# A change to a kernel

A Trainium2 kernel in Tile for eight cores. Each change is traced through the code before it is run; then its result is given, and at the end why.

## The inputs

From the reference program:

~~~python
D_MODEL = 2048
BATCH = 1
SEQ = 256
DEPTH = 1
HEAD_DIM = 64
SWA_Q_HEADS = D_MODEL // (2 * HEAD_DIM)
SWA_KV_HEADS = max(1, SWA_Q_HEADS // 8)
SWA_GROUP = SWA_Q_HEADS // SWA_KV_HEADS
SWA_WINDOW = 128
SWA_BLOCK = 128
MOBA_HEADS = D_MODEL // (2 * HEAD_DIM)
MOBA_BLOCK = 256
MOBA_TOPK = 3
MOBA_Q_CHUNK = 32
N_HEADS = SWA_Q_HEADS + MOBA_HEADS
D_SWA = SWA_Q_HEADS * HEAD_DIM
D_SWA_KV = SWA_KV_HEADS * HEAD_DIM
D_MOBA = MOBA_HEADS * HEAD_DIM
D_MIX = D_SWA + D_MOBA
D_QKV = D_SWA + 2 * D_SWA_KV + 3 * D_MOBA
SPLIT_POINTS = [D_SWA, D_SWA + D_SWA_KV, D_SWA + 2 * D_SWA_KV,
                D_SWA + 2 * D_SWA_KV + D_MOBA, D_SWA + 2 * D_SWA_KV + 2 * D_MOBA]
REL_BUCKETS = 32
REL_MAX_DISTANCE = 2048
N_GROUPS = 4
EXPERTS_PER_GROUP = 8
N_EXPERTS = N_GROUPS * EXPERTS_PER_GROUP
D_EXPERT = 512
EXPERT_TOPK = 2
EPS = 1e-6
NEG = -1e30
SCALE = 1.0 / math.sqrt(HEAD_DIM)
kernel_name = 'hybrid_swa_sink_moba_hmoe_adaln'
_drawn_inputs = setup_float32
def setup_float32(seed: int = 0) -> dict:
    key = jax.random.key(0)
    ks = jax.random.split(key, 20)
    def nrm(k, shape, scale):
        return jax.random.normal(k, shape, jnp.float32) * scale
    d = D_MODEL
    return {
        'x': nrm(ks[0], (BATCH, SEQ, d), 1.0),
        'c': nrm(ks[1], (BATCH, d), 1.0),
        'rel_bias': nrm(ks[2], (REL_BUCKETS, N_HEADS), 0.5),
        'w_ada': nrm(ks[3], (DEPTH, d, 6 * d), 0.5 * d ** -0.5),
        'b_ada': nrm(ks[4], (DEPTH, 6 * d), 0.1),
        'norm1_g': 1.0 + nrm(ks[5], (DEPTH, d), 0.02),
        'norm2_g': 1.0 + nrm(ks[6], (DEPTH, d), 0.02),
        'w_qkv': nrm(ks[7], (DEPTH, d, D_QKV), d ** -0.5),
        'attn_sinks': nrm(ks[8], (DEPTH, SWA_Q_HEADS), 0.5),
        'swa_out_g': 1.0 + nrm(ks[9], (DEPTH, D_SWA), 0.02),
        'moba_out_g': 1.0 + nrm(ks[10], (DEPTH, D_MOBA), 0.02),
        'w_o': nrm(ks[11], (DEPTH, D_MIX, d), D_MIX ** -0.5),
        'w_group': nrm(ks[12], (DEPTH, d, N_GROUPS), d ** -0.5),
        'b_group': nrm(ks[13], (DEPTH, N_GROUPS), 0.01),
        'w_expert_router': nrm(ks[14], (DEPTH, d, N_EXPERTS), d ** -0.5),
        'b_expert_router': nrm(ks[15], (DEPTH, N_EXPERTS), 0.01),
        'w_gate': nrm(ks[16], (DEPTH, N_EXPERTS, d, D_EXPERT), d ** -0.5),
        'w_up': nrm(ks[17], (DEPTH, N_EXPERTS, d, D_EXPERT), d ** -0.5),
        'w_down': nrm(ks[18], (DEPTH, N_EXPERTS, D_EXPERT, d), D_EXPERT ** -0.5),
        'final_g': 1.0 + nrm(ks[19], (d,), 0.02),
    }
def setup_float32(seed=0):
    import zlib
    import numpy as np
    out = dict(_drawn_inputs(seed))
    spreads = {}
    factors = {'norm1_g': 6.597,
     'norm2_g': 4.979,
     'attn_sinks': 8.0,
     'swa_out_g': 8.0,
     'moba_out_g': 8.0,
     'b_group': 8.0,
     'b_expert_router': 27.238,
     'final_g': 8.372}
    for name, (base, spread) in spreads.items():
        noise = np.random.default_rng([zlib.crc32(name.encode()), seed]).standard_normal(out[name].shape)
        drawn = base * np.exp(spread * noise) if base else spread * noise
        out[name] = __import__('jax').numpy.asarray(drawn.astype(out[name].dtype))
    for name, factor in factors.items():
        out[name] = (out[name] * factor).astype(out[name].dtype)
    return out
def setup_inputs():
    return {k: jnp.asarray(v).astype(jnp.bfloat16) for k, v in setup_float32(0).items()}
~~~

## The kernel

This version passes the check below.

~~~python
import math
import numpy as np
import ml_dtypes
from concourse import mybir
import concourse.bass as bass
from concourse.kernels.custom_comms.mesh import tile_mesh_einops_device, tile_mesh_allgather_device
F32 = mybir.dt.float32
BF = mybir.dt.bfloat16
U16 = mybir.dt.uint16
U32 = mybir.dt.uint32
ACT = mybir.ActivationFunctionType
ALU = mybir.AluOpType
AX = mybir.AxisListType
RG = [list(range(8))]
SYNC = mybir.DependencyInfo(mybir.DependencyClass.Sync, mybir.DependencyReason.DATA)
CAP = 64
NSLOT = 8
def input_shard_spec():
    C = ("core_a", "core_b", "hbm")
    return {
        "w_o": (None, None, C),
        "w_gate": (None, C, None, None),
        "w_up": (None, C, None, None),
        "w_down": (None, C, None, None),
        "w_group": (None, C, None),
        "w_expert_router": (None, C, None),
    }
def _onehot_table():
    d = 255 - np.arange(384)
    n = np.maximum(d, 0)
    nf = np.maximum(n, 1).astype(np.float32)
    large = 16 + (np.log(nf / np.float32(16)) / np.float32(math.log(2048 / 16)) * np.float32(16)).astype(np.int32)
    large = np.minimum(large, 31)
    b = np.where(n < 16, n, large)
    oh = np.zeros((2, 33, 384), np.float32)
    for t in range(2):
        ok = (d >= 0) & (d < 128) if t == 0 else d >= 0
        for i in range(384):
            oh[t, b[i] if ok[i] else 32, i] = 1.0
    return oh.astype(ml_dtypes.bfloat16)
def kernel(tc, ins, outs):
    nc = tc.nc
    pid = nc.partition_id()
    from contextlib import ExitStack
    with ExitStack() as es:
        P = es.enter_context
        cst = P(tc.sbuf_pool(name="cst", bufs=1))
        wk = P(tc.sbuf_pool(name="wk", bufs=1))
        ps = P(tc.psum_pool(name="ps", bufs=1))
        dr = P(tc.tile_pool(name="dr", bufs=1, space=bass.MemoryType.DRAM))
        def T(shape, dt=F32, name=None, pool=None, **k):
            return (pool or cst).tile(shape, dt, name=name, **k)
        def acc(name, shape=(128, 512), dt=F32):
            return ps.tile(list(shape), dt, name=name, tag="acc", bufs=6)
        def tmp(name, shape=(128, 512), dt=F32):
            return ps.tile(list(shape), dt, name=name, tag="tmp", bufs=2)
        def slot(name):
            return wk.tile([128, 8256], BF, name=name, tag="ew", bufs=NSLOT)
        bulk = []
        def load(out, in_, parts=1):
            w = out.shape[1] // parts
            for q in range(parts):
                i = nc.sync.dma_start(out=out[:, w * q : w * q + w], in_=in_[:, w * q : w * q + w])
                d = 6 if len(bulk) < 12 else 4
                if len(bulk) >= d:
                    tc.add_manual_dep(i.ins, bulk[-d].ins.name, SYNC, reason="bound the DMA queue")
                bulk.append(i)
        ET = mybir.EngineType
        P(tc.manual_schedule(engines={ET.PE, ET.DVE, ET.Activation, ET.Pool}))
        isM = pid // 4
        notM = (7 - pid) // 4
        off_q = pid * 256 + isM * 256
        off_k = (isM * 256 + isM * pid * 256 + 1024).with_bounds(min_val=1024, max_val=3072)
        off_v = (isM * 1280 + isM * pid * 256 + 1024).with_bounds(min_val=1024, max_val=4096)
        st = T([62, 128], BF, "st")
        stc = T([16, 128], BF, "stc")
        ba = ins["b_ada"][0].rearrange("(j r k p) -> r k j p", j=6, r=8, k=2)
        nc.scalar.dma_start(out=stc[:], in_=ins["c"][0].rearrange("(k p) -> k p", p=128))
        one = T([128, 1], F32, "one")
        nc.vector.memset(one[:], 1.0)
        nc.scalar.activation(one[:], one[:], ACT.Exp)
        for kk in range(2):
            nc.scalar.dma_start(out=st[48 + 6 * kk : 54 + 6 * kk, :], in_=ba[bass.ds(pid, 1), kk].rearrange("r j p -> (r j) p"))
        nc.scalar.dma_start(out=st[16:32, :], in_=ins["norm1_g"][0].rearrange("(k p) -> k p", p=128))
        tab = T([33, 4], BF, "tab")
        nc.gpsimd.memset(tab[32:33, :], -1e30)
        nc.gpsimd.dma_start(out=tab[0:32, :], in_=ins["rel_bias"][:, bass.ds(pid * 4, 4)])
        oh = T([33, 1, 384], BF, "oh")
        nc.gpsimd.dma_start(out=oh[:], in_=nc.inline_tensor(_onehot_table(), name="relpos_onehot")[:].rearrange("t b i -> b t i")[:, bass.ds(isM, 1), :])
        xs = T([128, 5280], BF, "xs", pool=wk, tag="xv")[:, 0:4096].rearrange("p (t n) -> p t n", t=2)
        for t in range(2):
            load(xs[:, t, :], ins["x"][0, 128 * t : 128 * t + 128, :])
        wav = ins["w_ada"][0].rearrange("(k p) (j n) -> p k j n", p=128, j=6)
        wa = {}
        sl_wa = slot("sl_wa01")
        xr = slot("xr")[:, 0:8192].bitcast(F32).rearrange("p (k n) -> p k n", k=16)
        sl_wb = slot("sl_wa43")
        sl_wc = slot("sl_wa25")
        sl_q1 = slot("sl_q1")
        sl_q2 = slot("sl_q2")
        hh = slot("hh")[:, 0:8192].rearrange("p (k l n) -> p k l n", k=16, l=2)
        def load_ada(j):
            sl, o = {0: (sl_wa, 0), 1: (sl_wa, 1), 4: (sl_wb, 0), 3: (sl_wb, 1), 2: (sl_wc, 0), 5: (sl_wc, 1)}[j]
            wa[j] = sl[:, 4096 * o : 4096 * o + 4096].rearrange("p (k n) -> p k n", k=16)
            load(wa[j], wav[:, :, j, bass.ds(pid * 256, 256)], 4)
        load_ada(0)
        nc.sync.dma_start(out=st[0:8, :], in_=ins["swa_out_g"][0].rearrange("(k p) -> k p", p=128))
        nc.sync.dma_start(out=st[8:16, :], in_=ins["moba_out_g"][0].rearrange("(k p) -> k p", p=128))
        nc.sync.dma_start(out=st[32:48, :], in_=ins["norm2_g"][0].rearrange("(k p) -> k p", p=128))
        nc.sync.dma_start(out=st[60:62, :], in_=ins["norm2_g"][0].rearrange("(r k p) -> r k p", r=8, p=128)[bass.ds(pid, 1)].rearrange("r k p -> (r k) p"))
        load_ada(1)
        wqv = ins["w_qkv"][0].rearrange("(k p) n -> p k n", p=128)
        wq = sl_q1[:, 0:2048].rearrange("p (k n) -> p k n", k=16)
        wk_ = sl_q1[:, 0:4096].rearrange("p (k n) -> p k n", k=16)
        load(wk_, wqv[:, :, bass.ds(off_k, 256)], 4)
        wq = sl_q1[:, 4096:8192].rearrange("p (k n) -> p k n", k=16)
        load(wq, wqv[:, :, bass.ds(off_q, 256)], 4)
        wv = sl_q2[:, 0:4096].rearrange("p (k n) -> p k n", k=16)
        wkd = sl_q2[:, 4096:8192].rearrange("p (k n) -> p k n", k=16)
        load(wv, wqv[:, :, bass.ds(off_v, 256)], 4)
        for j in (4, 3, 2, 5):
            load_ada(j)
        wo = T([128, 16, 256], BF, "wo", pool=wk, tag="wo")
        load(wo, ins["w_o"][0].rearrange("(k p) n -> p k n", p=128)[:, :, :], 4)
        def eye(name, dt, fill, base, mult, step):
            t = T([128, 128], dt, name)
            nc.gpsimd.memset(t[:], 0.0)
            nc.gpsimd.affine_select(out=t[:], in_=t[:], compare_op=ALU.not_equal, fill=fill, base=base, pattern=[[step, 128]], channel_multiplier=mult)
            return t
        idf = eye("idf", F32, 1.0, 0, 1, -1)
        idb = T([128, 128], BF, "idb")
        nc.gpsimd.tensor_copy(idb[:], idf[:])
        onf = T([128, 128], F32, "onf")
        nc.gpsimd.memset(onf[:], 1.0)
        snk = T([128, 32], BF, "snk")
        nc.gpsimd.memset(snk[:], -1e30)
        nc.gpsimd.dma_start(out=snk[:, 0:16], in_=ins["attn_sinks"][0:1, :].broadcast_to([128, 16]))
        wrb = T([128, 2, 36], BF, "wrb")
        nc.gpsimd.dma_start(out=wrb[:, :, 0:4], in_=ins["w_group"][0].rearrange("(k p) n -> p k n", p=128))
        nc.gpsimd.dma_start(out=wrb[:, :, 4:36], in_=ins["w_expert_router"][0].rearrange("(k p) n -> p k n", p=128))
        io64 = T([128, 64], F32, "io64")
        nc.gpsimd.iota(io64[:], pattern=[[1, 64]], base=0, channel_multiplier=0, allow_small_or_imprecise_dtypes=True)
        io4 = io64[:, 0:4]
        onb = T([128, 128], BF, "onb")
        nc.gpsimd.memset(onb[:], 1.0)
        jmat = eye("jmat", BF, 1.0, -127, 1, 1)
        nhalf = T([128, 4], F32, "nhalf")
        nc.gpsimd.memset(nhalf[:], -0.5)
        def rsq(name, ss, n, w):
            v = T([128, w], F32, name + "v")
            nc.vector.tensor_scalar(v[:], ss, 1.0 / n, 1e-6, op0=ALU.mult, op1=ALU.add)
            r = T([128, w], F32, name)
            nc.gpsimd.tensor_tensor(r[:], v[:], nhalf[:, 0:w], op=ALU.pow)
            return r
        pstc = tmp("pstc", (128, 1024), BF)
        nc.tensor.transpose(pstc[:, 0:16], stc[:], idb[0:16, 0:16])
        ccol = T([128, 16], F32, "ccol")
        nc.vector.tensor_copy(ccol[:], pstc[:, 0:16])
        ce = T([128, 16], F32, "ce")
        nc.scalar.activation(ce[:], ccol[:], ACT.Exp, scale=-1.0)
        nc.vector.tensor_scalar(ce[:], ce[:], 1.0, None, op0=ALU.add)
        nc.vector.reciprocal(ce[:], ce[:])
        nc.vector.tensor_tensor(ce[:], ce[:], ccol[:], op=ALU.mult)
        chl = T([128, 16, 2], BF, "chl")
        nc.vector.tensor_copy(chl[:, :, 0], ce[:])
        nc.vector.tensor_tensor(chl[:, :, 1], ce[:], chl[:, :, 0], op=ALU.subtract)
        ssx = T([128, 2], F32, "ssx")
        junk = T([128, 512], BF, "junk", pool=wk)
        jx = hh[:, 0:4, :, :].rearrange("p k l n -> p (k l n)")
        for t in range(2):
            nc.scalar.activation(jx, xs[:, t, :], ACT.Square, accum_out=ssx[:, t : t + 1])
        pxs = []
        for g in range(4):
            px = acc(f"px{g}", (128, 4, 256), BF)
            for i in range(4):
                for t in range(2):
                    nc.tensor.transpose(px[:, i, 128 * t : 128 * t + 128], xs[:, t, (4 * g + i) * 128 : (4 * g + i + 1) * 128], idb[:])
            pxs.append(px)
        pst = tmp("pst", (128, 1024), BF)
        nc.tensor.transpose(pst[:, 0:62], st[:], idb[0:62, 0:62])
        cols = T([128, 62], F32, "cols")
        nc.vector.tensor_copy(cols[:], pst[:, 0:62])
        tab8 = T([33, 4], BF, "tab8")
        nc.vector.tensor_scalar(tab8[:], tab[:], 8.0, None, op0=ALU.mult)
        r1 = rsq("r1", ssx[:], 2048.0, 2)
        dg = T([128, 2, 128], F32, "dg1")
        rbp = acc("rbp")
        for t in range(2):
            nc.vector.tensor_scalar(dg[:, t, :], idf[:], r1[:, t : t + 1], None, op0=ALU.mult)
        wrd = dr.tile([4, 384], BF, name="wrd")
        bt = T([128, 4, 384], BF, "bt")
        wr_ = T([4, 384], BF, "wrow")
        pw = tmp("pw")
        nc.tensor.matmul(pw[0:4, 0:384], tab8[:], oh[:, 0, :], start=True, stop=True)
        nc.scalar.copy(wr_[:], pw[0:4, 0:384])
        nc.gpsimd.dma_start(out=wrd[:], in_=wr_[:])
        def mod_list(parts, name, pm):
            n = len(parts)
            seq = []
            for ji, j in enumerate(parts):
                for kk in range(2):
                    c0 = 2 * (kk * n + ji)
                    for k in range(16):
                        seq.append((pm[:, c0 : c0 + 2], wa[j][:, k, kk * 128 : kk * 128 + 128], chl[:, k, :], k))
            return [lambda a=a: nc.tensor.matmul(a[0], a[1], a[2], start=(a[3] == 0), stop=(a[3] == 15)) for a in seq]
        def mod_fin(parts, name, pm):
            n = len(parts)
            m = T([128, 2, n], F32, "mod" + name)
            pmv = pm[:, 0 : 4 * n].rearrange("p (q h) -> p q h", h=2)
            mv = m[:].rearrange("p k j -> p (k j)")
            nc.vector.tensor_copy(mv, pmv[:, :, 0])
            nc.vector.tensor_tensor(mv, mv, pmv[:, :, 1], op=ALU.add)
            for kk in range(2):
                for ji, j in enumerate(parts):
                    nc.vector.tensor_tensor(m[:, kk, ji : ji + 1], m[:, kk, ji : ji + 1], cols[:, 48 + 6 * kk + j : 49 + 6 * kk + j], op=ALU.add)
            return m
        def run(seq, n=None):
            for f in seq[:n]:
                f()
            del seq[:n]
        pma = tmp("pma")
        ma_ = mod_list([0, 1], "a", pma)
        run(ma_, 40)
        for t in range(2):
            nc.tensor.matmul(rbp[:, 128 * t : 128 * t + 128], onf[:], dg[:, t, :], start=True, stop=True)
        run(ma_)
        def warm(n, lhs, rhs):
            pw_ = tmp("warm")
            w = rhs.shape[1]
            for _ in range(n):
                nc.tensor.matmul(pw_[0 : lhs.shape[1], 0:w], lhs, rhs, start=True, stop=True)
        rb = T([128, 1, 256], F32, "rb")
        nc.vector.tensor_copy(rb[:, 0, :], rbp[:, 0:256])
        def xrow(g):
            nc.vector.tensor_tensor(xr[:, 4 * g : 4 * g + 4, :], pxs[g][:], rb[:].to_broadcast([128, 4, 256]), op=ALU.mult)
        warm(9, onb[:], xs[:, 0, 0:512])
        m01 = mod_fin([0, 1], "a", pma)
        ev1 = T([128, 8, 4], F32, "ev1")
        tile_mesh_allgather_device(tc, ev1[:], m01[:].rearrange("p k j -> p (k j)"), "R p f -> S p R f", replica_groups=RG)
        base = wrd[:, :]
        nc.gpsimd.dma_start(out=bt[:, :, 128:384], in_=bass.AP(base.tensor, base.offset, [[1, 128], [384, 4], [1, 256]]))
        def kcopy(eng, j):
            o = ((isM * j + notM * (pid // 2)) * 64).with_bounds(min_val=0, max_val=192)
            eng(wkd[:, :, 64 * j : 64 * j + 64], wk_[:, :, bass.ds(o, 64)])
        kcopy(nc.scalar.copy, 0)
        kcopy(nc.scalar.copy, 1)
        xrow(0)
        xrow(1)
        xrow(2)
        ev1v = ev1[:].rearrange("p r (k j) -> p (r k) j", j=2)
        sh1 = T([128, 16], F32, "sh1")
        nc.vector.tensor_copy(sh1[:], ev1v[:, :, 0])
        a1 = T([128, 16], F32, "a1")
        nc.vector.scalar_tensor_tensor(a1[:], ev1v[:, :, 1], 1.0, cols[:, 16:32], op0=ALU.add, op1=ALU.mult)
        for k in range(16):
            if k == 3:
                xrow(3)
            sc, bi = a1[:, k : k + 1], sh1[:, k : k + 1]
            nc.scalar.activation(hh[:, k, 0, :], xr[:, k, :], ACT.Identity, bias=bi, scale=sc)
            nc.vector.tensor_scalar(xr[:, k, :], xr[:, k, :], sc, bi, op0=ALU.mult, op1=ALU.add)
            (nc.gpsimd if k % 3 else nc.vector).tensor_tensor(hh[:, k, 1, :], xr[:, k, :], hh[:, k, 0, :], op=ALU.subtract)
        kcopy(nc.scalar.copy, 2)
        kcopy(nc.scalar.copy, 3)
        nc.gpsimd.tensor_copy(bt[:, :, 0:128], bt[:, :, 256:384])
        sk8 = T([128, 4], F32, "sk8")
        nc.vector.tensor_scalar(sk8[:], snk[:, bass.ds(pid * 4, 4)], 8.0, None, op0=ALU.mult)
        skf = T([128, 4], F32, "skf")
        nc.vector.tensor_copy(skf[:], snk[:, bass.ds(pid * 4, 4)])
        gy = T([128, 2], F32, "gy")
        nc.vector.tensor_copy(gy[:], cols[:, bass.ds(pid * 2, 2)])
        wrf = T([128, 2, 36], F32, "wrf")
        nc.vector.tensor_copy(wrf[:], wrb[:])
        loc4 = T([128, 4], F32, "loc4")
        nc.vector.tensor_copy(loc4[:], io64[:, bass.ds(pid * 4, 4)])
        xo = T([128, 2, 256], F32, "xo")
        nc.vector.tensor_copy(xo[:], xs[:, :, bass.ds(pid * 256, 256)])
        id8 = T([128, 128], BF, "id8")
        nc.gpsimd.tensor_scalar(id8[:], idf[:], 0.125, None, op0=ALU.mult)
        ust = T([128, 128], BF, "ust")
        nc.gpsimd.affine_select(out=ust[:], in_=onb[:], compare_op=ALU.is_gt, fill=0.0, base=0, pattern=[[1, 128]], channel_multiplier=-1)
        bq = T([128, 4, 32], F32, "bq")
        nc.gpsimd.tensor_tensor(bq[:, 0, :], idf[:, 0:32], idf[:, 32:64], op=ALU.add)
        nc.gpsimd.tensor_tensor(bq[:, 1, :], idf[:, 64:96], idf[:, 96:128], op=ALU.add)
        nc.gpsimd.tensor_tensor(bq[:, 0, :], bq[:, 0, :], bq[:, 1, :], op=ALU.add)
        for i in range(1, 4):
            nc.gpsimd.tensor_copy(bq[:, i, :], bq[:, 0, :])
        bsum = T([128, 64], BF, "bsum")
        b16 = T([128, 16], F32, "b16")
        nc.gpsimd.memset(bsum[:], 0.0)
        nc.gpsimd.tensor_tensor(b16[:], bq[:, 0, 0:16], bq[:, 0, 16:32], op=ALU.add)
        nc.gpsimd.tensor_copy(bsum[:, 0:16], b16[:])
        nc.gpsimd.tensor_copy(bsum[:, 48:64], b16[:])
        brb = T([128, 36], BF, "brb")
        nc.gpsimd.dma_start(out=brb[:, 0:4], in_=ins["b_group"][0:1, :].broadcast_to([128, 4]))
        nc.gpsimd.dma_start(out=brb[:, 4:36], in_=ins["b_expert_router"][0:1, :].broadcast_to([128, 32]))
        fg = T([128, 512], BF, "fg")
        for q in range(4):
            nc.gpsimd.dma_start(out=fg[32 * q : 32 * q + 32, :], in_=ins["final_g"][512 * q : 512 * q + 512].unsqueeze(0).broadcast_to([32, 512]))
        rm = T([128, 4, 2], F32, "rm")
        nb = T([128, 4, 2], F32, "nb")
        den = T([128, 4, 2], F32, "den")
        rden = T([128, 4, 2, 1], F32, "rden")
        qk = [T([128, 256], F32, f"qk{i}", pool=wk, tag=f"qk{i}") for i in range(4)]
        vv = T([128, 2, 4, 64], F32, "vv", pool=wk)
        flags = lambda k, l: dict(start=(k == 0 and l == 0), stop=(k == 15 and l == 1))
        def project(outs_):
            seq = []
            for k in range(16):
                for l in range(2):
                    def f(k=k, l=l):
                        for kind, w_, o_ in outs_:
                            if kind == "T":
                                nc.tensor.matmul(o_, w_(k), hh[:, k, l, :], **flags(k, l))
                            else:
                                nc.tensor.matmul(o_, hh[:, k, l, 128 * kind : 128 * kind + 128], w_(k), **flags(k, l))
                    seq.append(f)
            return seq
        def scores(g):
            q_, k_ = qk[2 * g], qk[2 * g + 1]
            Ss = [acc(f"S{2 * g + i}") for i in range(2)]
            for i in range(2):
                h, S = 2 * g + i, Ss[i]
                nc.tensor.matmul(S[:, 0:384], jmat[:], bt[:, h, :], start=True, stop=False)
            for i in range(2):
                S, pr = Ss[i], slice(64 * i, 64 * i + 64)
                nc.tensor.matmul(S[:, 0:128], q_[pr, 0:128], k_[pr, 0:128], start=False, stop=False)
                nc.tensor.matmul(S[:, 128:384], q_[pr, 128:256], k_[pr, :], start=False, stop=True)
            return Ss
        def softmax(h, S):
            nc.vector.tensor_reduce(rm[:, h, 0:1], S[:, 0:128], axis=AX.X, op=ALU.max)
            nc.vector.tensor_reduce(rm[:, h, 1:2], S[:, 128:384], axis=AX.X, op=ALU.max)
            nc.vector.tensor_scalar(nb[:, h, :], rm[:, h, :], sk8[:, h : h + 1], -0.125, op0=ALU.max, op1=ALU.mult)
            pe = T([128, 384], F32, "pe", pool=wk, tag="sA", bufs=2)
            nc.scalar.activation(pe[:, 0:128], S[:, 0:128], ACT.Exp, bias=nb[:, h, 0:1], scale=0.125, accum_out=den[:, h, 0:1])
            nc.scalar.activation(pe[:, 128:384], S[:, 128:384], ACT.Exp, bias=nb[:, h, 1:2], scale=0.125, accum_out=den[:, h, 1:2])
            es_ = T([128, 2], F32, f"es{h}")
            nc.scalar.activation(es_[:], nb[:, h, :], ACT.Exp, bias=skf[:, h : h + 1])
            return pe, es_
        def rdens(g, es2):
            for i in range(2):
                nc.vector.tensor_tensor(den[:, 2 * g + i, :], den[:, 2 * g + i, :], es2[i][:], op=ALU.add)
            hs = slice(2 * g, 2 * g + 2)
            nc.vector.reciprocal(rden[:, hs, :, 0], den[:, hs, :])
        def transp(pes, t):
            nb_ = t + 1
            pt = tmp(f"pt{t}")
            for i in range(2):
                for b in range(nb_):
                    o = (nb_ * i + b) * 128
                    nc.tensor.transpose(pt[:, o : o + 128], pes[i][:, 128 * (t + b) : 128 * (t + b) + 128], idf[:])
            ptS = T([128, 512], F32, f"ptS{t}", pool=wk, tag="sB", bufs=2)
            if t:
                nc.scalar.copy(ptS[:, 0:256], pt[:, 0:256])
                nc.vector.tensor_copy(ptS[:, 256:512], pt[:, 256:512])
            else:
                nc.vector.tensor_copy(ptS[:, 0:256], pt[:, 0:256])
            return ptS
        def values(g, ptS, t, py):
            for i in range(2):
                for b in range(t + 1):
                    o = ((t + 1) * i + b) * 128
                    nc.tensor.matmul(py[:, i, :], ptS[:, o : o + 128], vv[:, b, 2 * g + i, :], start=(b == 0), stop=(b == t))
        evy_ = slot("evy")[:].bitcast(U16).rearrange("p (g t r f) -> p g t r f", g=2, t=2, r=8)
        evb = evy_.bitcast(BF)
        myt = [T([128, 2, 258], U16, f"my{g}") for g in range(2)]
        def y_norm(g, t, py):
            ysb = T([128, 2, 64], F32, f"ysb{t}", pool=wk, tag="op", bufs=4)
            nc.vector.tensor_tensor(ysb[:], py[:, 0:2], rden[:, 2 * g : 2 * g + 2, t, :].to_broadcast([128, 2, 64]), op=ALU.mult)
            ysq = T([128, 128], F32, f"ysq{t}", pool=wk, tag="op", bufs=4)
            ss = myt[g][:].bitcast(BF)[:, t, 256:258].bitcast(F32)
            nc.scalar.activation(ysq[:], ysb[:].rearrange("p h d -> p (h d)"), ACT.Square, accum_out=ss)
            return ysb
        def y_send(cc, g, t, ysb):
            my = myt[g][:].bitcast(BF)[:, t]
            pyT = tmp(f"pyT{t}")
            nc.tensor.transpose(pyT[:, 0:128], ysb[:].rearrange("p h d -> p (h d)"), idf[:])
            yT = T([128, 128], F32, f"yT{t}", pool=wk, tag="sg", bufs=2)
            nc.scalar.activation(my[:, 0:128], pyT[:, 0:128], ACT.Copy, scale=gy[:, g : g + 1])
            nc.vector.tensor_scalar(yT[:], pyT[:, 0:128], gy[:, g : g + 1], None, op0=ALU.mult)
            nc.vector.tensor_tensor(my[:, 128:256], yT[:], my[:, 0:128], op=ALU.subtract)
            cc.remote_dma_broadcast_einops(evy_[:, g, t], myt[g][:, t, :], remote_sem=cc.sems[t], repeat="R p f -> S p R f")
        def exchange_y(g):
            return tc.collective(replica_groups=RG, shared_outs=[evy_[:, g, 0], evy_[:, g, 1]], sems=2)
        def wait_y(cc, g):
            for t in range(2):
                cc.wait_inc(cc.sems[t], 16, acquire=[evy_[:, g, t]])
        def qkproj(g):
            a_, b_ = acc(f"pq{g}"), acc(f"pk{g}")
            return a_, b_, project([
                ("T", lambda k: wq[:, k, 128 * g : 128 * g + 128], a_[:, 0:256]),
                ("T", lambda k: wkd[:, k, 128 * g : 128 * g + 128], b_[:, 0:256]),
            ])
        def mix(main, n, side, m):
            for _ in range(min(n, len(main))):
                run(main, 1)
                run(side, m)
        def py_(g, t):
            return acc(f"py{g}{t}", (128, 8, 64))
        pq, pk, seq = qkproj(0)
        run(seq)
        nc.vector.tensor_copy(qk[0][:], pq[:, 0:256])
        nc.scalar.copy(qk[1][:], pk[:, 0:256])
        pv = [acc(f"pv{t}") for t in range(2)]
        seqv = project([(t, lambda k: wv[:, k, :], pv[t][:, 0:256]) for t in range(2)])
        run(seqv, 2)
        Ss = scores(0)
        pmb = acc("pmb")
        PB = [4, 3, 2, 5]
        mb_ = mod_list(PB, "b", pmb)
        run(seqv, 8)
        mix(seqv, 22, mb_, 3)
        pes = [softmax(i, Ss[i]) for i in range(2)]
        rdens(0, [e[1] for e in pes])
        pes = [e[0] for e in pes]
        for j in range(4):
            o = ((isM * j + notM * (pid // 2 + 2)) * 64).with_bounds(min_val=0, max_val=192)
            for t in range(2):
                (nc.scalar.copy if t else nc.vector.tensor_copy)(vv[:, t, j, :], pv[t][:, bass.ds(o, 64)])
        p0, p1 = transp(pes, 0), transp(pes, 1)
        pq, pk, seq = qkproj(1)
        mix(seq, 3, mb_, 3)
        pyt = [py_(0, t) for t in range(2)]
        values(0, p0, 0, pyt[0])
        values(0, p1, 1, pyt[1])
        with exchange_y(0) as cc:
            y0, y1 = y_norm(0, 0, pyt[0]), y_norm(0, 1, pyt[1])
            mix(seq, 5, mb_, 3)
            y_send(cc, 0, 0, y0)
            y_send(cc, 0, 1, y1)
            wait_y(cc, 0)
        mix(seq, 12, mb_, 4)
        run(mb_)
        m2 = mod_fin(PB, "b", pmb)
        a2o = T([128, 2], F32, "a2o")
        nc.vector.scalar_tensor_tensor(a2o[:], m2[:, :, 0], 1.0, cols[:, 60:62], op0=ALU.add, op1=ALU.mult)
        g1b = T([128, 256], F32, "g1b")
        shw = T([128, 2, 128], F32, "shw")
        wra = T([128, 2, 36], F32, "wra")
        dg1 = T([128, 2, 128], F32, "dgg1")
        for kk in range(2):
            nc.vector.tensor_scalar(dg1[:, kk, :], idf[:], m2[:, kk, 2:3], None, op0=ALU.mult)
            nc.scalar.activation(shw[:, kk, :], onf[:], ACT.Copy, scale=m2[:, kk, 1:2])
            nc.vector.tensor_scalar(wra[:, kk, :], wrf[:, kk, :], a2o[:, kk : kk + 1], None, op0=ALU.mult)
        run(seq)
        nc.vector.tensor_copy(qk[2][:], pq[:, 0:256])
        nc.scalar.copy(qk[3][:], pk[:, 0:256])
        pcb = tmp("pcb")
        for kk in range(2):
            nc.tensor.matmul(pcb[:, 0:36], shw[:, kk, :], wrf[:, kk, :], start=(kk == 0), stop=(kk == 1))
        m2x = T([128, 44], F32, "m2x")
        nc.vector.tensor_copy(m2x[:, 0:8], m2[:].rearrange("p k j -> p (k j)"))
        nc.vector.tensor_copy(m2x[:, 8:44], pcb[:, 0:36])
        ev2 = T([128, 8, 44], F32, "ev2")
        tile_mesh_allgather_device(tc, ev2[:], m2x[:], "R p f -> S p R f", replica_groups=RG)
        Ss = scores(1)
        pes = [softmax(2 + i, Ss[i]) for i in range(2)]
        rdens(1, [e[1] for e in pes])
        pes = [e[0] for e in pes]
        pos_ = [[acc(f"po{a}{t}") for a in range(2)] for t in range(2)]
        def oproj(g, t):
            seq = []
            for a in range(2):
                for r in range(4 * a, 4 * a + 4):
                    for l in range(2):
                        seq.append(lambda a=a, r=r, l=l: nc.tensor.matmul(pos_[t][a][:, 0:256], evb[:, g, t, r, 128 * l : 128 * l + 128], wo[:, 2 * r + g, :], start=(g == 0 and r == 4 * a and l == 0), stop=(g == 1 and r == 4 * a + 3 and l == 1)))
            return seq
        o00, o01 = oproj(0, 0), oproj(0, 1)
        run(o00)
        p0, p1 = transp(pes, 0), transp(pes, 1)
        run(o01, 5)
        pyt = [py_(1, t) for t in range(2)]
        values(1, p0, 0, pyt[0])
        values(1, p1, 1, pyt[1])
        sab = T([128, 2, 2], F32, "sab")
        def yscale(t):
            nc.vector.tensor_reduce(sab[:, t, :], evb[:, :, t, :, 256:258].bitcast(F32).rearrange("p g (a r) f -> p a g (r f)", a=2), axis=AX.XY, op=ALU.add)
            return rsq(f"rab{t}", sab[:, t, :], 1024.0, 2)
        with exchange_y(1) as cc:
            y0 = y_norm(1, 0, pyt[0])
            y1 = y_norm(1, 1, pyt[1])
            y_send(cc, 1, 0, y0)
            run(o01, 2)
            y_send(cc, 1, 1, y1)
            wait_y(cc, 1)
        run(o01)
        pg1 = tmp("pg1")
        for kk in range(2):
            nc.tensor.matmul(pg1[:, 128 * kk : 128 * kk + 128], onf[:], dg1[:, kk, :], start=True, stop=True)
        nc.vector.tensor_copy(g1b[:], pg1[:, 0:256])
        warm(8, onb[:], fg[:])
        mx = T([128, 2, 256], BF, "mx")
        ml_ = T([128, 148], U16, "ml")
        mxf = ml_[:].bitcast(F32)
        x2 = T([128, 2, 256], F32, "x2", pool=wk, tag="x2")
        run(oproj(1, 0))
        run(oproj(1, 1))
        x2T = T([128, 2, 256], F32, "x2T", pool=wk, tag="x2T")
        plg = tmp("plg")
        for t in range(2):
            rab = yscale(t)
            u = T([128, 256], F32, f"u{t}", pool=wk, tag=f"qk{t}")
            nc.scalar.activation(u[:], pos_[t][0][:, 0:256], ACT.Copy, scale=rab[:, 0:1])
            nc.vector.scalar_tensor_tensor(x2[:, t, :], pos_[t][1][:, 0:256], rab[:, 1:2], u[:], op0=ALU.mult, op1=ALU.add)
            nc.vector.tensor_tensor(x2[:, t, :], x2[:, t, :], g1b[:], op=ALU.mult)
            nc.vector.tensor_tensor(x2[:, t, :], x2[:, t, :], xo[:, t, :], op=ALU.add)
            nc.scalar.activation(junk[:, 0:256], x2[:, t, :], ACT.Square, accum_out=mxf[:, 72 + t : 73 + t])
            px2 = acc(f"px2{t}")
            for kk in range(2):
                nc.tensor.transpose(px2[:, 128 * kk : 128 * kk + 128], x2[:, t, 128 * kk : 128 * kk + 128], idf[:])
            nc.scalar.copy(x2T[:, t, :], px2[:, 0:256])
            (nc.gpsimd.tensor_copy if t == 0 else nc.vector.tensor_copy)(mx[:, t, :], x2[:, t, :])
            for kk in range(2):
                nc.tensor.matmul(plg[:, 36 * t : 36 * t + 36], x2T[:, t, 128 * kk : 128 * kk + 128], wra[:, kk, :], start=(kk == 0), stop=(kk == 1))
        nc.vector.tensor_copy(mxf[:, 0:72], plg[:, 0:72])
        xv = T([128, 5280], BF, "evx", pool=wk, tag="xv")
        evx = xv[:, 0:4096].rearrange("p (r f) -> p r f", r=8)
        evl_ = xv[:, 4096:5280].rearrange("p (r f) -> p r f", r=8).bitcast(U16)
        with tc.collective(replica_groups=RG, shared_outs=[evl_, evx], sems=2) as cc:
            cc.remote_dma_broadcast_einops(evl_, ml_[:], remote_sem=cc.sems[0], repeat="R p f -> S p R f")
            cc.remote_dma_broadcast_einops(evx, mx[:].rearrange("p t c -> p (t c)"), remote_sem=cc.sems[1], repeat="R p f -> S p R f")
            cc.wait_inc(cc.sems[0], 16, acquire=[evl_])
            cc.wait_inc(cc.sems[1], 16, acquire=[evx])
        ev2v = ev2[:, :, 0:8].rearrange("p r (k j) -> p r k j", j=4)
        cb = T([128, 36], F32, "cb")
        nc.vector.tensor_reduce(cb[:], ev2[:, :, 8:44].rearrange("p r f -> p f r"), axis=AX.X, op=ALU.add)
        nc.vector.tensor_tensor(cb[:], cb[:], brb[:], op=ALU.add)
        a2 = T([128, 16], F32, "a2")
        nc.vector.scalar_tensor_tensor(a2[:].rearrange("p (r k) -> p r k", k=2), ev2v[:, :, :, 0], 1.0, cols[:, 32:48].rearrange("p (r k) -> p r k", k=2), op0=ALU.add, op1=ALU.mult)
        sh2 = T([128, 16], F32, "sh2")
        nc.vector.tensor_copy(sh2[:].rearrange("p (r k) -> p r k", k=2), ev2v[:, :, :, 1])
        g2c = T([128, 16], F32, "g2c")
        nc.vector.tensor_copy(g2c[:].rearrange("p (r k) -> p r k", k=2), ev2v[:, :, :, 3])
        evlf = evl_.bitcast(F32)
        L = T([128, 74], F32, "L")
        lg = T([128, 2, 36], F32, "lg")
        g8 = T([128, 2, 8], F32, "g8")
        gm = T([128, 2, 8], F32, "gm")
        gi = T([128, 2, 8], U32, "gi")
        gif = T([128, 2, 1], F32, "gif")
        ngm = T([128, 2, 1], F32, "ngm")
        gs = T([128, 2], F32, "gs")
        ge = T([128, 2, 4], F32, "ge")
        pen = T([128, 2, 4, 1], F32, "pen")
        em = T([128, 2, 4, 8], F32, "em")
        vm = T([128, 2, 8], F32, "vm")
        vi = T([128, 2, 8], U32, "vi")
        vif = T([128, 2, 2, 1], F32, "vif")
        nc.vector.memset(g8[:], -3.0e38)
        nc.vector.tensor_reduce(L[:, 72:74], evlf[:, :, 72:74].rearrange("p r f -> p f r"), axis=AX.X, op=ALU.add)
        r2 = rsq("r2", L[:, 72:74], 2048.0, 2)
        nc.vector.tensor_reduce(L[:, 0:72], evlf[:, :, 0:72].rearrange("p r f -> p f r"), axis=AX.X, op=ALU.add)
        for t in range(2):
            nc.vector.scalar_tensor_tensor(lg[:, t, :], L[:, 36 * t : 36 * t + 36], r2[:, t : t + 1], cb[:], op0=ALU.mult, op1=ALU.add)
        nc.vector.tensor_copy(g8[:, :, 0:4], lg[:, :, 0:4])
        warm(4, lg[:, 0, :], onf[:])
        for t in range(2):
            nc.vector.max(gm[:, t, :], g8[:, t, :])
            nc.vector.max_index(gi[:, t, :], gm[:, t, :], g8[:, t, :])
        nc.gpsimd.tensor_scalar(ngm[:], gm[:, :, 0:1], -1.0, None, op0=ALU.mult)
        for t in range(2):
            nc.scalar.activation(ge[:, t, :], lg[:, t, 0:4], ACT.Exp, bias=ngm[:, t, :], accum_out=gs[:, t : t + 1])
        nc.vector.tensor_copy(gif[:], gi[:, :, 0:1])
        nc.vector.tensor_tensor(pen[:, :, :, 0], io4.unsqueeze(1).to_broadcast([128, 2, 4]), gif[:].to_broadcast([128, 2, 4]), op=ALU.is_equal)
        nc.vector.tensor_scalar(pen[:], pen[:], -1.0, 1e30, op0=ALU.add, op1=ALU.mult)
        nc.vector.tensor_tensor(em[:], lg[:, :, 4:36].rearrange("p t (g e) -> p t g e", g=4), pen[:].to_broadcast([128, 2, 4, 8]), op=ALU.add)
        warm(3, em[:, 0].rearrange("p g e -> p (g e)"), onf[:])
        for t in range(2):
            ev_ = em[:, t].rearrange("p g e -> p (g e)")
            nc.vector.max(vm[:, t, :], ev_)
            nc.vector.max_index(vi[:, t, :], vm[:, t, :], ev_)
        nc.vector.tensor_copy(vif[:, :, :, 0], vi[:, :, 0:2])
        Mm = T([128, 2, 2, 4], F32, "Mm")
        nc.vector.tensor_tensor(Mm[:], vif[:].to_broadcast([128, 2, 2, 4]), loc4[:].unsqueeze(1).unsqueeze(1).to_broadcast([128, 2, 2, 4]), op=ALU.is_equal)
        Mg = T([128, 2, 4, 1], F32, "Mg")
        Mb = T([128, 2, 4], BF, "Mb")
        nc.vector.tensor_tensor(Mb[:], Mm[:, :, 0, :], Mm[:, :, 1, :], op=ALU.add)
        ppos = tmp("ppos")
        nc.tensor.matmul(ppos[:, 0:4], ust[:], Mb[:, 0, :], start=True, stop=True)
        nc.tensor.matmul(ppos[:, 4:8], ust[:], Mb[:, 1, :], start=True, stop=False)
        nc.tensor.matmul(ppos[:, 4:8], onb[:], Mb[:, 0, :], start=False, stop=True)
        pos = T([128, 2, 4, 1], F32, "pos")
        posv = pos[:].rearrange("p t e o -> p t (e o)")
        nc.vector.tensor_scalar(posv, Mb[:], -1000.0, 1000.0, op0=ALU.mult, op1=ALU.add)
        warm(4, Mb[:].rearrange("p t e -> p (t e)"), fg[:])
        dv = T([128, 2, 1], F32, "dv")
        nc.vector.tensor_tensor(dv[:], vm[:, :, 1:2], vm[:, :, 0:1], op=ALU.subtract)
        nc.scalar.activation(dv[:], dv[:], ACT.Exp)
        nc.scalar.activation(junk[:, 0:1], dv[:, 0, :], ACT.Silu)
        nc.vector.tensor_tensor(posv, posv, ppos[:, 0:8].rearrange("p (t e) -> p t e", t=2), op=ALU.add)
        eqs = T([128, 2, 4, CAP], BF, "eqs")
        sel = T([128, 2, 4, CAP], BF, "sel")
        for t in range(2):
            nc.vector.tensor_tensor(eqs[:, t], io64[:].unsqueeze(1).to_broadcast([128, 4, CAP]), pos[:, t].to_broadcast([128, 4, CAP]), op=ALU.is_equal)
            nc.vector.tensor_scalar(sel[:, t], eqs[:, t], r2[:, t : t + 1], None, op0=ALU.mult)
        h2 = T([128, 16, 4 * CAP], BF, "h2", pool=wk, tag="wo")
        for k in range(16):
            r, kk = k // 2, k % 2
            ph = acc(f"ph{k}")
            for t in range(2):
                nc.tensor.matmul(ph[:, 0:256], evx[:, r, 256 * t + 128 * kk : 256 * t + 128 * kk + 128], sel[:, t].rearrange("p e c -> p (e c)"), start=(t == 0), stop=(t == 1))
            if k % 2:
                nc.vector.tensor_scalar(h2[:, k, :], ph[:, 0:256], a2[:, k : k + 1], sh2[:, k : k + 1], op0=ALU.mult, op1=ALU.add)
            else:
                nc.scalar.activation(h2[:, k, :], ph[:, 0:256], ACT.Identity, bias=sh2[:, k : k + 1], scale=a2[:, k : k + 1])
        pgp = T([128, 2, 1], F32, "pgp")
        nc.vector.reciprocal(pgp[:, :, 0], gs[:])
        wt = T([128, 2, 2, 1], F32, "wt")
        dn = T([128, 2, 1], F32, "dn")
        nc.vector.tensor_scalar(dn[:], dv[:], 1.0, None, op0=ALU.add)
        nc.vector.reciprocal(dn[:], dn[:])
        nc.vector.tensor_tensor(wt[:, :, 0, :], dn[:], pgp[:], op=ALU.mult)
        nc.vector.tensor_tensor(wt[:, :, 1, :], wt[:, :, 0, :], dv[:], op=ALU.mult)
        nc.vector.tensor_tensor(Mm[:], Mm[:], wt[:].to_broadcast([128, 2, 2, 4]), op=ALU.mult)
        nc.vector.tensor_tensor(Mg[:, :, :, 0], Mm[:, :, 0, :], Mm[:, :, 1, :], op=ALU.add)
        ew = {}
        for e in range(4):
            for nm in ("w_gate", "w_up"):
                t = slot(f"e{nm}{e}")[:, 0:8192].rearrange("p (k n) -> p k n", k=16)
                src = ins[nm][0, e].rearrange("(k p) n -> p k n", p=128)
                load(t, src, 8)
                ew[nm, e] = t
        CH = [(0, 512), (512, 512), (1024, 512), (1536, 256), (1792, 256)]
        for n, (c0, cw) in enumerate(CH):
            t = slot(f"ewd{n}")[:, 0 : 16 * cw].rearrange("p (e k n) -> p e k n", e=4, k=4)
            for e in range(4):
                load(t[:, e], ins["w_down"][0, e].rearrange("(k p) n -> p k n", p=128)[:, :, c0 : c0 + cw], cw // 256)
            ew["d", n] = t
        hid = T([128, 4, 4, CAP], BF, "hid", pool=wk, tag="x2T")
        seg = T([128, 2, 4, CAP], BF, "seg")
        sgT = T([128, 2, 256], BF, "sgT")
        for t in range(2):
            nc.gpsimd.tensor_tensor(seg[:, t], eqs[:, t], Mg[:, t].to_broadcast([128, 4, CAP]), op=ALU.mult)
        g2b = T([128, 2048], BF, "g2b")
        def g2part(n):
            pg = tmp(f"pg{n}")
            dgb = T([128, 4, 128], BF, "dgb", pool=wk, tag="op", bufs=4)
            for i in range(4):
                k = 4 * n + i
                nc.gpsimd.tensor_scalar(dgb[:, i, :], idf[:], g2c[:, k : k + 1], None, op0=ALU.mult)
            for i in range(4):
                nc.tensor.matmul(pg[:, 128 * i : 128 * i + 128], onb[:], dgb[:, i, :], start=True, stop=True)
            nc.scalar.copy(g2b[:, 512 * n : 512 * n + 512], pg[:])
        for e in range(4):
            if e >= 2:
                g2part(2 * e - 4)
                g2part(2 * e - 3)
            pgu = acc(f"pgu{e}", (128, 2, 4, CAP))
            for gu, nm in enumerate(("w_gate", "w_up")):
                for m in range(4):
                    for k in range(16):
                        nc.tensor.matmul(pgu[:, gu, m, :], ew[nm, e][:, k, 128 * m : 128 * m + 128], h2[:, k, CAP * e : CAP * e + CAP], start=(k == 0), stop=(k == 15))
            sg = T([128, 4, CAP], F32, "sg", pool=wk, tag="sg", bufs=2)
            nc.scalar.activation(sg[:], pgu[:, 0], ACT.Silu)
            nc.vector.tensor_tensor(hid[:, e], sg[:], pgu[:, 1], op=ALU.mult)
        psg = tmp("psg", (128, 4, 256), BF)
        for pr in range(2):
            for t in range(2):
                nc.tensor.transpose(psg[:, pr, 128 * t : 128 * t + 128], seg[:, t, 2 * pr : 2 * pr + 2, :].rearrange("p e c -> p (e c)"), idb[:])
        nc.vector.tensor_copy(sgT[:], psg[:, 0:2, :])
        evxx = evx.rearrange("p r (t c) -> p r t c", t=2)
        p3 = tmp("p3")
        ss3 = T([128, 4], F32, "ss3")
        nc.gpsimd.memset(ss3[:], 0.0)
        pend = []
        rxa = T([128, 4096], BF, "rxa", pool=wk, tag="wo")
        def csum(c0, cw, rx):
            q, cc = c0 // 512, c0 % 512
            for t in range(2):
                nc.tensor.matmul((p3 if c0 < 1792 else p3b)[32 * q : 32 * q + 32, cc : cc + cw], bsum[:, 32 * t : 32 * t + 32], rx[:, t, :], start=(t == 0), stop=(t == 1))
        def down(n):
            c0, cw = CH[n]
            op_ = []
            for pr in range(2):
                pd = acc(f"pd{n}{pr}")
                if n >= 3:
                    warm(2, onb[:], fg[:])
                for k in range(4):
                    for j in range(2):
                        nc.tensor.matmul(pd[64 * j : 64 * j + 64, 0:cw], hid[:, 2 * pr + j, k, :], ew["d", n][:, 2 * pr + j, k, :], start=(k == 0), stop=(k == 3))
                o = T([128, 512], BF, "op", pool=wk, tag="op", bufs=4)
                nc.vector.tensor_tensor(o[:, 0:cw], pd[:, 0:cw], g2b[:, c0 : c0 + cw], op=ALU.mult)
                op_.append(o)
            return op_
        def scatter(n, op_):
            c0, cw = CH[n]
            pt_ = T([128, 2, cw], BF, f"part{cw}", pool=wk, tag="sA", bufs=2)
            pas = [acc(f"pa{n}{t}") for t in range(2)]
            for t in range(2):
                nc.tensor.matmul(pas[t][:, 0:cw].rearrange("p (r c) -> p r c", c=256), id8[:], evxx[:, c0 // 256 : (c0 + cw) // 256, t, :], start=True, stop=False)
            for pr in range(2):
                for t in range(2):
                    nc.tensor.matmul(pas[t][:, 0:cw], sgT[:, pr, 128 * t : 128 * t + 128], op_[pr][:, 0:cw], start=False, stop=(pr == 1))
            for t in range(2):
                (nc.scalar.copy if t else nc.vector.tensor_copy)(pt_[:, t, :], pas[t][:, 0:cw])
            rx = rxa[:, 2 * c0 : 2 * c0 + 2 * cw].rearrange("p (t c) -> p t c", t=2)
            cc.remote_dma_broadcast_einops(rx, pt_[:], remote_sem=cc.sems[n], rearrange="R (S a) t c -> S (R a) t c")
            pend.append((c0, cw, rx))
        rxs = [rxa[:, 2 * c0 : 2 * c0 + 2 * cw] for c0, cw in CH]
        with tc.collective(replica_groups=RG, shared_outs=rxs, sems=len(CH)) as cc:
            o0 = down(0)
            o1 = down(1)
            scatter(0, o0)
            scatter(1, o1)
            for n in range(2, len(CH)):
                scatter(n, down(n))
            for n in range(len(CH)):
                cc.wait_inc(cc.sems[n], 16, acquire=[rxs[n]])
        for n in range(4):
            csum(*pend[n])
        pf = T([128, 512], F32, "pf", pool=wk, tag="sB", bufs=2)
        nc.vector.tensor_tensor(pf[0:96, :], p3[0:96, :], fg[0:96, :], op=ALU.mult)
        nc.vector.tensor_tensor(pf[96:128, 0:256], p3[96:128, 0:256], fg[96:128, 0:256], op=ALU.mult)
        p3b = tmp("p3b")
        nc.scalar.activation(junk[0:96, :], p3[0:96, :], ACT.Square, accum_out=ss3[0:96, 0:1])
        nc.scalar.activation(junk[96:128, 0:256], p3[96:128, 0:256], ACT.Square, accum_out=ss3[96:128, 2:3])
        csum(*pend[-1])
        nc.scalar.activation(junk[96:128, 256:512], p3b[96:128, 256:512], ACT.Square, accum_out=ss3[96:128, 1:2])
        nc.vector.tensor_tensor(pf[96:128, 256:512], p3b[96:128, 256:512], fg[96:128, 256:512], op=ALU.mult)
        ps3 = acc("ps3")
        for i in range(3):
            nc.tensor.matmul(ps3[:, 0:1], bq[:].rearrange("p a b -> p (a b)"), ss3[:, i : i + 1], start=(i == 0), stop=(i == 2))
        r3 = rsq("r3", ps3[:, 0:1], 2048.0, 1)
        evo = slot("fin")[:, 0:4096].rearrange("p (r c) -> p r c", r=8)
        ov = outs[0][0].rearrange("(t r a) (q c) -> q t a r c", t=2, r=8, q=4)
        x3 = T([128, 512], BF, "x3", pool=wk)
        nc.vector.tensor_scalar(x3[:, 0:256], pf[:, 0:256], r3[:], None, op0=ALU.mult)
        nc.scalar.activation(x3[:, 256:512], pf[:, 256:512], ACT.Copy, scale=r3[:])
        with tc.collective(replica_groups=RG, shared_outs=[evo[0:64], evo[64:128]], sems=2) as cc:
            for h in range(2):
                hs = slice(64 * h, 64 * h + 64)
                cc.remote_dma_broadcast_einops(evo[hs], x3[hs, :], remote_sem=cc.sems[h], repeat="R p f -> S p R f")
            for h in range(2):
                cc.wait_inc(cc.sems[h], 16, acquire=[evo[64 * h : 64 * h + 64]])
        for q in range(4):
            for t in range(2):
                lo = 32 * q + 16 * t
                (nc.sync if t else nc.scalar).dma_start(out=ov[q, t], in_=evo[lo : lo + 16])
~~~

## The check

Each version is built for the chip and then run in the instruction-level simulator with its race detector on. The run must end, and the outputs must be finite and agree with the reference within bounds. A version can fail by a data race, a semaphore race, a deadlock, NaN or inf, wrong values, a read of memory that it has not written, or a refusal by the build. The simulator fills memory that was never written with NaN and refuses most reads of bytes that still belong to an earlier tile. Tile gives a tile its slot at its first write; tiles of one tag take their slots in the order in which the code first writes them, while other ready work may be reordered; a deadlock over slots is found when the kernel is built.

## Change 1, to the kernel above

~~~diff
--- before.py
+++ after.py
@@ -663,17 +663,28 @@
         nc.gpsimd.memset(ss3[:], 0.0)
         pend = []
         rxa = T([128, 4096], BF, "rxa", pool=wk, tag="wo")
-        def csum(c0, cw, rx):
+        p3c, p3b = acc("p3c"), acc("p3b")
+        pf = T([128, 512], F32, "pf", pool=wk, tag="sB", bufs=2)
+        def csum(n):
+            c0, cw, rx = pend[n]
             q, cc = c0 // 512, c0 % 512
+            rows, cs = slice(32 * q, 32 * q + 32), slice(cc, cc + cw)
+            d = {3: p3c, 4: p3b}.get(n, p3)
             for t in range(2):
-                nc.tensor.matmul((p3 if c0 < 1792 else p3b)[32 * q : 32 * q + 32, cc : cc + cw], bsum[:, 32 * t : 32 * t + 32], rx[:, t, :], start=(t == 0), stop=(t == 1))
+                nc.tensor.matmul(d[rows, cs], bsum[:, 32 * t : 32 * t + 32], rx[:, t, :], start=(t == 0), stop=(t == 1))
+        def stats(rows, cs, d, i):
+            nc.scalar.activation(junk[rows, cs], d[rows, cs], ACT.Square, accum_out=ss3[rows, i : i + 1])
+            nc.vector.tensor_tensor(pf[rows, cs], d[rows, cs], fg[rows, cs], op=ALU.mult)
         def down(n):
             c0, cw = CH[n]
             op_ = []
             for pr in range(2):
                 pd = acc(f"pd{n}{pr}")
-                if n >= 3:
-                    warm(2, onb[:], fg[:])
+                if n >= 3 and pr == 0:
+                    warm(3, onb[:], fg[:])
+                if n == 4 and pr == 1:
+                    csum(2)
+                    stats(slice(0, 96), slice(0, 512), p3, 0)
                 for k in range(4):
                     for j in range(2):
                         nc.tensor.matmul(pd[64 * j : 64 * j + 64, 0:cw], hid[:, 2 * pr + j, k, :], ew["d", n][:, 2 * pr + j, k, :], start=(k == 0), stop=(k == 3))
@@ -697,25 +708,19 @@
             pend.append((c0, cw, rx))
         rxs = [rxa[:, 2 * c0 : 2 * c0 + 2 * cw] for c0, cw in CH]
         with tc.collective(replica_groups=RG, shared_outs=rxs, sems=len(CH)) as cc:
-            o0 = down(0)
-            o1 = down(1)
-            scatter(0, o0)
-            scatter(1, o1)
-            for n in range(2, len(CH)):
-                scatter(n, down(n))
+            scatter(0, down(0))
+            scatter(1, down(1))
+            scatter(2, down(2))
+            csum(0)
+            scatter(3, down(3))
+            csum(1)
+            scatter(4, down(4))
             for n in range(len(CH)):
                 cc.wait_inc(cc.sems[n], 16, acquire=[rxs[n]])
-        for n in range(4):
-            csum(*pend[n])
-        pf = T([128, 512], F32, "pf", pool=wk, tag="sB", bufs=2)
-        nc.vector.tensor_tensor(pf[0:96, :], p3[0:96, :], fg[0:96, :], op=ALU.mult)
-        nc.vector.tensor_tensor(pf[96:128, 0:256], p3[96:128, 0:256], fg[96:128, 0:256], op=ALU.mult)
-        p3b = tmp("p3b")
-        nc.scalar.activation(junk[0:96, :], p3[0:96, :], ACT.Square, accum_out=ss3[0:96, 0:1])
-        nc.scalar.activation(junk[96:128, 0:256], p3[96:128, 0:256], ACT.Square, accum_out=ss3[96:128, 2:3])
-        csum(*pend[-1])
-        nc.scalar.activation(junk[96:128, 256:512], p3b[96:128, 256:512], ACT.Square, accum_out=ss3[96:128, 1:2])
-        nc.vector.tensor_tensor(pf[96:128, 256:512], p3b[96:128, 256:512], fg[96:128, 256:512], op=ALU.mult)
+        csum(3)
+        stats(slice(96, 128), slice(0, 256), p3c, 1)
+        csum(4)
+        stats(slice(96, 128), slice(256, 512), p3b, 2)
         ps3 = acc("ps3")
         for i in range(3):
             nc.tensor.matmul(ps3[:, 0:1], bq[:].rearrange("p a b -> p (a b)"), ss3[:, i : i + 1], start=(i == 0), stop=(i == 2))
~~~

### Trace

1. The hunks in order.
 - `csum` takes an index, reads `pend[n]`, and writes `p3`, `p3c` (n=3) or `p3b` (n=4). `p3c` and `p3b` come from tag "acc" (6 slots). `pf` (tag "sB") is declared earlier.
 - `stats(rows, cs, d, i)` is new: an ACT Square into `junk` and `ss3`, and a DVE product into `pf`.
 - `down`: `warm(3)` at pr 0 for n≥3. At n=4, pr=1 it calls `csum(2)` and `stats` over rows 0 to 95 of `p3`.
 - The collective body interleaves `down`, `scatter`, `csum(0)` and `csum(1)`. The `wait_inc` loop stays last in the body.
 - After the collective: `csum(3)`, `stats` on `p3c`, `csum(4)`, `stats` on `p3b`. The old block that ran every `csum` after the waits is gone.

2. Indices. `pend` grows by one per `scatter`.
 - At `csum(0)` it holds 3 entries, and at `csum(1)` 4. Inside `down(4)` it still holds 4, so `pend[2]` exists.
 - n=0: c0=0, rows 0:32, cols 0:512. n=2: c0=1024, rows 64:96. n=3: c0=1536, q=3, cc=0, rows 96:128, cols 0:256. n=4: c0=1792, q=3, cc=256, cols 256:512.
 - `d[rows, cs]` is [32, 256] for the last two, and `rx[:, t, :]` is 256 wide. The shapes agree.

3. Accumulation bits. `csum(0)`, `csum(1)` and `csum(2)` each open a group with start at t=0 in `p3`, in quadrants 0, 1 and 2. The Trainium skill's PSUM page says a first matmul clears bits in its bank for the quadrants it writes only, so these three are independent. `csum(3)` and `csum(4)` share quadrant 3 but have separate tiles, hence separate banks. No partial sum is lost.

4. Does anything now read `p3` rows 96:128, which are never written? `stats` on `p3` covers `slice(0, 96)`; the quadrant 3 reads go to `p3c` at 0:256 and `p3b` at 256:512, each just written. `ss3` is memset to 0, and columns 0, 1 and 2 are then filled for their rows. `pf` receives rows 0:96 in full and rows 96:128 in two halves, before `x3` reads it. Each write precedes its read.

5. PSUM slots. Could the new "acc" tiles block the ring? A slot is taken at first write. `p3c` is first written in `csum(3)`, after all of `pd` and `pa`, followed by `p3b` and `ps3`; earlier tiles have their readers already issued. In "tmp", `p3` is first written at `csum(0)`, after `psg`, whose reader `nc.vector.tensor_copy(sgT[:], ...)` is already issued. The warm tiles of `down(3)` and `down(4)` use the other slot, and nothing reads them. With 2 slots no cycle forms.

6. SBUF tags. "op" has 4 slots: each `down` makes 2 tiles, consumed by its own `scatter`, so there is less pressure than before. "sA" has 2 slots: the third part tile waits for the send of the first, as before. `pf` in "sB" follows the `ptS` tiles, which are long read. No growth.

7. Operand legality. `nc.scalar.activation(junk[rows, cs], d[rows, cs], ...)` reads PSUM and writes SBUF. The DVE product takes one PSUM input and `fg` from SBUF, both starting at partition 0 or both at 96. The matmul outputs start at partitions 0, 32, 64 or 96. All legal.

8. Who writes `rx` before `csum(0)` reads it? `rx` is a view of `rxa`, and no local engine writes it. Its bytes come from `cc.remote_dma_broadcast_einops(rx, pt_[:], remote_sem=cc.sems[n], ...)` on all eight cores. Arrival is known only through `cc.wait_inc(cc.sems[n], 16, acquire=[rxs[n]])`.

9. The PE order by hand inside the collective: `down(0)`, scatter 0 matmuls, `down(1)`, scatter 1, `down(2)`, scatter 2, then the two `csum(0)` matmuls reading `rxa[:, 0:1024]`. Next come `down(3)`, scatter 3, `csum(1)` reading `rxa[:, 1024:2048]`, then `down(4)` pr 0, `csum(2)` reading `rxa[:, 2048:3072]`, pr 1, scatter 4. Only then comes `for n in range(len(CH)): cc.wait_inc(...)`. So sems[0], sems[1] and sems[2] are awaited after their buffers are read.

10. Does some other edge close it? The candidates:
 - The scatter's own issue. That is a send from this core; the bytes of `rx` come from peers as well, and the send's issue says nothing of arrival. The DMA page of the Trainium skill states that only the full completion count means the data has landed.
 - The tile dependence on `rxa`. The acquire stands later in program order than the reads, so any edge it creates runs from the read to the acquire. That is the wrong direction.
 - The scheduler moving the reads. PE is under `manual_schedule`, and the code order places the reads first.
 - The earlier `exchange_y(1)` body runs `run(o01, 2)`, but that reads `evb[:, 0, 1]`, acquired by the previous exchange. It gives no cover for a buffer of the open collective.
 No line orders the peers' writes before the PE reads.

11. What the reads meet. Between the send of chunk 0 and `csum(0)` lie `down(1)`, `scatter(1)`, `down(2)` and `scatter(2)`: dozens of matmuls of 512 columns, several microseconds. The bytes of chunk 0 may well have landed, giving right values with no ordering. If a peer is late, the PE reads `rxa` before it is written, where the "wo" slot last held `h2`; that would be a read of another tile's bytes. `csum(2)` has the shortest gap, with `down(3)`, scatter 3 and half of `down(4)` in between. The lack of order holds whichever case occurs.

12. `csum(3)` and `csum(4)` come after all five waits and are ordered by the acquires.

13. Weighing. Indices, PSUM banks, slots and operands close. The fault is steps 8 to 10: three reads of remotely written SBUF ahead of the waits that acquire it. A race between the remote DMA writes and the PE reads is certain on every schedule; a read of unwritten or stale bytes depends on timing and ranks second. The forecast is that the race detector reports a data race on `rxa`.

Verdict before the run: it fails with a data race (chance of passing: 6 in 100).

### Result

The version failed with a data race.

~~~text
concourse.bass_interp.WorkerRaceCondition: Worker process crashed during simulation: 1 (exit code 1), 4 (exit code 1), 5 (exit code -15), 7 (exit code -9)
Worker 1 raised bass_rust.RaceCondition: Multi-core race on rxa_1997: prior op issued by core 0, current op issued by core 0 (detected on core 0)
READ(rxa_1997) without proper synchronization with prior op WRITE(rxa_1997) that updates collective_0_88 to 18, but this READ only waited on collective_0_88 >= 16.
Prior Instruction I-2036 :  PL RemoteDMABroadcastHostgenTriggerAnt wait:S[monotonic_255]>=R[Pool_monotonic_255_cnt] out=[dt.bfloat16@rxa_1997_set:[[4096, 128], [1, 1024]]] in=[dt.bfloat16@part512_2025_set:[[1024, 128], [1, 1024]]] contiguous_bytes=2048 remote_sem=101 remote_sem_name=collective_0_88 local_sem_update=SyncUpdate(sync_type='semaphore', id=131, ant_name='DMAHOSTGEN2_88', update_mode='sem-add-imm', update_value=16, update_reg=None) src_stride_d=4194304 src_stride_i=262144 src_stride_j=0 dst_stride_s=4194304 dst_stride_i=262144 dst_stride_j=0 dim_i=16 dim_j=1 dst_shared=False cce=0 c [cut]
Current Instruction I-2105 :  PE Matmult wait:S[DMAHOSTGEN1_88]>=64 out=[dt.float32@p3_1994_set:[[512, 32], [1, 512]]] in=[dt.bfloat16@rxa_1997_set:[[4096, 128], [1, 512]], dt.bfloat16@bsum_461_set:[[64, 128], [1, 32]]] start_tensor_calc=True stop_tensor_calc=False tile_size=(128, 32) tile_position=(0, 0) ldweights=False  layer=timed_kernel
Prior Instruction Traceback:
File "kernel.py", line 711, in kernel
scatter(0, down(0))
File "kernel.py", line 707, in scatter
cc.remote_dma_broadcast_einops(rx, pt_[:], remote_sem=cc.sems[n], rearrange="R (S a) t c -> S (R a) t c")
Current Instruction 
~~~

## Trying a fix

Steps 8 to 10 found this. I-2105 is the `csum(0)` matmul reading `rxa`; the core's own send I-2036 lifts `collective_0_88` to 18. The 16 waited on is likely an earlier collective's count. Each `wait_inc` must precede its `csum`; `scatter` covers all five.

~~~diff
--- before.py
+++ after.py
@@ -706,4 +706,5 @@
             rx = rxa[:, 2 * c0 : 2 * c0 + 2 * cw].rearrange("p (t c) -> p t c", t=2)
             cc.remote_dma_broadcast_einops(rx, pt_[:], remote_sem=cc.sems[n], rearrange="R (S a) t c -> S (R a) t c")
+            cc.wait_inc(cc.sems[n], 16, acquire=[rxs[n]])
             pend.append((c0, cw, rx))
         rxs = [rxa[:, 2 * c0 : 2 * c0 + 2 * cw] for c0, cw in CH]
@@ -716,6 +717,4 @@
             csum(1)
             scatter(4, down(4))
-            for n in range(len(CH)):
-                cc.wait_inc(cc.sems[n], 16, acquire=[rxs[n]])
         csum(3)
         stats(slice(96, 128), slice(0, 256), p3c, 1)
~~~

Each chunk is announced once, straight after its send, so every `csum(n)` waits for all eight senders' increments of 2. The declaration holds no engine, and each chunk's sends precede its reads on every core, so no cycle forms. `rxs` is bound before the first `scatter` call. The remaining risk is a fault hidden so far among the interleaved PSUM tiles or the early `stats`; steps 3 to 6 of the trace make that small. Chance of passing: 87 in 100.

The patched version passed the check.

The run confirms that one `cc.wait_inc` per chunk, right after its send in `scatter`, orders the early reads. The patched version was not run on a chip. It cures the fault and keeps the interleaving. PE can now be held at `csum(0)`, `csum(1)` and `csum(2)` until a chunk arrives, an order those reads need. The head of `csum` is another place for the declaration, if the last two calls move inside the collective and the local number `cc` in `q, cc = c0 // 512, c0 % 512` gets another name, since it hides the collective's `cc`.

## Why change 1 failed

By default `cc.wait_inc` executes nothing; it makes this core's later accesses of the acquired buffer wait for the count. A read placed ahead of it gets no wait on arrival. In the kernel before the change every `csum` followed the loop of waits, so all the reads of `rx` were covered.

On a chip this can do harm: no printed wait ties the read to the peers' data, and the skill's DMA page gives only the full count as proof of landing. Not run.

The trace in hindsight. The forecast was right, and steps 8 to 10 decided it. Recounted for step 11: 16 + 6 + 16 + 6 = 44 matmuls of 512 columns lie between the send of chunk 0 and `csum(0)`; before `csum(2)` there are 12,800 columns, indeed the shortest gap of the three. The result settles that no dependence on `rxa` orders the reported read. Step 11's stale-bytes reading stays not run. The patched version keeps the banks, tags and indices of steps 2 to 7, and it passed.

To carry over. When a change moves a read of remotely pushed SBUF earlier, check that the `cc.wait_inc` acquiring that buffer stands before the read in code order, since the acquire covers only later accesses.
